# A change to a kernel

A Trainium2 kernel in raw Bass. Each change is traced through the code before it is run; then its result is given, and at the end why.

## The inputs

From the reference program:

~~~python
D_MODEL = 1024
BATCH = 1
SEQ = 256
DEPTH = 2
P_DIM = 256
D_FF = 2816
ML_HEADS = 4
ML_QK_DIM = 64
ML_V_DIM = 128
ML_CHUNK = 64
SW_Q_HEADS = 8
SW_KV_HEADS = 2
SW_HEAD_DIM = 64
WINDOW = 128
REL_BUCKETS = 32
REL_MAX_DIST = 128
EPS = 1e-6
ML_QK_W = ML_HEADS * ML_QK_DIM
ML_V_W = ML_HEADS * ML_V_DIM
SW_Q_W = SW_Q_HEADS * SW_HEAD_DIM
SW_KV_W = SW_KV_HEADS * SW_HEAD_DIM
SPLITS = (ML_QK_W, ML_QK_W, ML_V_W, ML_V_W, ML_HEADS, ML_HEADS, SW_Q_W, SW_KV_W, SW_KV_W, D_MODEL, D_MODEL)
D_IN = 2 * ML_QK_W + 2 * ML_V_W + 2 * ML_HEADS + SW_Q_W + 2 * SW_KV_W + 2 * D_MODEL
D_MIX = D_MODEL
D_CONV = D_MIX // 4
D_POOL = D_MIX // 4
D_ATTN = D_MIX // 2
N_HEADS = 4
HEAD_DIM = D_ATTN // (2 * N_HEADS)
V_DIM = 2 * HEAD_DIM
CONV_WIDTH = 31
POOL_WINDOWS = (2, 4, 8, 16)
N_POOL_GROUPS = len(POOL_WINDOWS)
POOL_GROUP_DIM = D_POOL // N_POOL_GROUPS
D_FF_2 = 256 * ((8 * D_MODEL // 3 + 255) // 256)
D_IN_2 = 2 * D_CONV + D_POOL + 3 * D_ATTN
Q_BLOCK = 128
def setup_inputs(seed=0):
    out = dict(first_inputs(seed))
    for name, value in second_inputs(seed + 1).items():
        if name != "x":
            out[name + "_2"] = value
    return out
def setup_inputs(seed=0):
    import zlib
    import numpy as np
    out = dict(_drawn_inputs(seed))
    spreads = {}
    factors = {'b_igate': 64.0,
     'q_norm': 5.946,
     'k_norm': 4.553,
     'sinks': 8.0,
     'ple_norm': 3.219,
     'ffn1_norm_2': 4.734,
     'mix_norm_2': 2.669,
     'conv_dw_bias_2': 4.148,
     'conv_ln_gain_2': 7.411,
     'conv_ln_bias_2': 7.102,
     'q_norm_2': 5.892,
     'k_norm_2': 5.709,
     'lambda_q1_2': 5.548,
     'lambda_k1_2': 3.854,
     'attn_subln_2': 5.222,
     'ffn2_norm_2': 6.426}
    for name, (base, spread) in spreads.items():
        noise = np.random.default_rng([zlib.crc32(name.encode()), seed]).standard_normal(out[name].shape)
        drawn = base * np.exp(spread * noise) if base else spread * noise
        out[name] = __import__('jax').numpy.asarray(drawn.astype(out[name].dtype))
    for name, factor in factors.items():
        out[name] = (out[name] * factor).astype(out[name].dtype)
    return out
~~~

## The kernel

This version passes the check below. Parts that the changes do not touch are left out, as marked.

~~~python
import math
from contextlib import ExitStack
import numpy as np
import concourse.bass as bass
from concourse import mybir
F32 = mybir.dt.float32
F32R = mybir.dt.float32r
BF16 = mybir.dt.bfloat16
ALU = mybir.AluOpType
ACT = mybir.ActivationFunctionType
AXX = mybir.AxisListType.X
P = 128
D = 1024
S = 256
# ... lines 15 to 17 left out
EPS = 1e-6
UC = 1024
NEG = -1.0e30
RAW_SLOTS = 4
W_SLOTS = 5
H_SLOTS = 8
LAST_H = [(NF - 2) % H_SLOTS, (NF - 1) % H_SLOTS]
AHEAD = W_SLOTS - 2
OUT2 = [2, 3, 0, 1, 4, 5, 6, 7]
BC1 = [("oln", 512), ("sink", 8), ("gb", 8)]
BC2 = [("post", 1024), ("lam", 256)]
AT_FIRST = [0, 1, 2, 3, 0, 1, 2, 3]
TO_FFN = [4, 5, 6, 7, 0, 1, 2, 3]
TO_MIX = [4, 5, 6, 7, 4, 5, 6, 7]
TO_GATE = [4, 5, 6, 7, 6, 7, 6, 7]
AFTER_GATE = [0, 2, 4, 5, 1, 3, 0, 2]
MIXED = [4, 6, 0, 2, 5, 7, 4, 6]
# ... lines 35 to 41 stand in the diff
    for name, n in items:
        out[name] = (at, at + n)
        at += n
    return out, at
def ffn_order():
    order = [("gu", 0, 0), ("gu", 1, 0), ("gu", 0, 1), ("gu", 1, 1)]
    for f in range(2, NF):
        order += [("gu", f, 0), ("gu", f, 1)]
        if f > 2:
            order.append(("o", f - 3, 0))
    return order + [("o", f, 0) for f in range(NF - 3, NF)]
SHARED = {
# ... lines 54 to 61 left out
    "squares": "ss key_a q_sq hA_sq q_sq2 k_sq2 val2_a",
    "exps": "pexp es em E mexp lam_a",
    "means": "norm_v q_v q2_v k2_v hA_v y_v",
# ... lines 65 to 70 left out
    "set": "cold half rb1 ones z_pad",
# ... lines 72 to 75 left out
class Signals:
# ... lines 77 to 83 left out
    def raised(self, event, key, by):
# ... lines 85 to 87 left out
        self.value[(event,) + key] = self.count[name]
        return s, by
    def up(self, name, *key):
        return self.raised(name, key, 1)
    def landed(self, name, *key):
        return self.raised(name, key, 16)
    def at(self, event, *key):
        s = self.sem(SEMAPHORE.get(event, event))
        return s, 1 if self.counting else self.value[(event,) + key]
# ... lines 97 to 109 left out
    def wait_ge(self, sem, value):
        if self.passed.get(sem.name, 0) < value:
            self.passed[sem.name] = value
            self.eng.wait_ge(sem, value)
def program(nc, d, out):
    ctx = ExitStack()
    with ctx:
        def sb(name, shape, dt=F32):
            return ctx.enter_context(nc.sbuf_tensor(name, shape, dt))
        signals = Signals(lambda name: ctx.enter_context(nc.semaphore(name)))
        up, at, landed = signals.up, signals.at, signals.landed
        raw = [sb(f"raw{i}", [P, UC]) for i in range(RAW_SLOTS)]
        whi = [sb(f"whi{i}", [P, UC], F32R) for i in range(W_SLOTS)]
        wlo = [sb(f"wlo{i}", [P, UC], F32R) for i in range(W_SLOTS)]
# ... lines 124 to 127 left out
        X = sb("X", [P, 2, D])
        junk = sb("junk", [P, D], BF16)
# ... lines 130 to 140 left out
        pb = [ctx.enter_context(nc.psum_tensor(f"pb{i}", [P, 512], F32)) for i in range(8)]
# ... lines 142 to 184 left out
        E = headed(part1("E"), 4)
# ... lines 186 to 194 left out
        post_gain, lam_rows = (part2("bc")[:, bc2[n][0]:bc2[n][1]] for n in ("post", "lam"))
# ... lines 196 to 207 left out
        def col(layer, name, n):
            key = (layer, name)
            if key not in columns:
                a = used_columns[layer]
                used_columns[layer] = a + n
                assert a + n <= 400
                columns[key] = st[:, layer % 2, a:a + n]
            return columns[key]
# ... lines 216 to 256 left out
        OB = [[0, 1], [2, 3]]
        WIDE = [(t, OB[t][n], n * 512, 512) for n in range(2) for t in range(2)]
        def ended(u, j):
            return at("used", u, j) if ("used", u, j) in signals.value else at("used", u)
        def x_event(n, t, h):
            return at("x", n, t, h)
        def tensor(pe, w):
            empties = {}
            def fill(b):
                if b in empties:
                    for event in empties[b] if isinstance(empties[b], list) else [empties[b]]:
                        w.wait_ge(*at(*event))
            def unit_job(u, j, jobs, job, lh, ll, parts, ready, begin, end):
                w.wait_ge(*at("lo", u))
                h, l = whi[u % W_SLOTS], wlo[u % W_SLOTS]
                t, bank, c0, n = job
                if begin:
                    fill(bank)
                o = pb[bank][:, 0:n]
                for i, (c, base) in enumerate(parts):
                    ready(c, t)
                    ah, al = lh[:, c, t * P:(t + 1) * P], ll[:, c, t * P:(t + 1) * P]
                    bh, bl = h[:, base + c0:base + c0 + n], l[:, base + c0:base + c0 + n]
                    done = i == len(parts) - 1
                    pe.matmul(o, ah, bh, start=begin and i == 0, stop=False)
                    pe.matmul(o, ah, bl, start=False, stop=False)
                    ins = pe.matmul(o, al, bh, start=False, stop=end and done)
                if j == jobs - 1:
                    ins.then_inc(*up("used", u))
                elif end:
                    ins.then_inc(*up("used", u, j))
            def unit(u, jobs, lh, ll, parts, ready, begin, end, at_job=None):
                for j, job in enumerate(jobs):
                    if at_job is not None:
                        at_job(j)
                    unit_job(u, j, len(jobs), job, lh, ll, parts, ready, begin, end)
            def x_ready(n):
                def ready(c, t):
                    w.wait_ge(*at("xl", n, c))
                return ready
            def turn_x(n, c):
                b = banks_of(n)[c]
                fill(b)
                for t in range(2):
                    w.wait_ge(*(x_event(n, t, c // 4) if n else at(f"xin{min(c // 2, 2)}")))
                    ins = pe.transpose(pb[b][:, t * P:(t + 1) * P], X[:, t, c * P:(c + 1) * P], ident[:, :])
                ins.then_inc(*up("xt", n, c))
                empties[b] = ("xl", n, c)
            def rest(n):
                for c in range(4, 8):
                    turn_x(n, c)
            def tail(u, lh, ll, chunks, ready, m):
                w.wait_ge(*at("lo", u + 1))
                for n, t in [(0, 0), (0, 1), (1, 0), (1, 1)] if m != LAST else [(0, 0), (1, 0), (0, 1), (1, 1)]:
# ... lines 311 to 316 stand in the diff
                        h, l = whi[(u + i) % W_SLOTS], wlo[(u + i) % W_SLOTS]
                        ah, al = lh[:, c, t * P:(t + 1) * P], ll[:, c, t * P:(t + 1) * P]
                        pe.matmul(o, ah, h[:, n * 512:n * 512 + 512], start=False, stop=False)
                        pe.matmul(o, ah, l[:, n * 512:n * 512 + 512], start=False, stop=False)
                        ins = pe.matmul(o, al, h[:, n * 512:n * 512 + 512], start=False, stop=i == 1)
                        if n == 1 and t == 1:
                            ins.then_inc(*up("used", u + i))
# ... lines 324 to 331 stand in the diff
                        fill(b + 1)
# ... lines 333 to 349 stand in the diff
                    ins.then_inc(*up("used", u))
                    empties[b], empties[b + 1] = ("gsum", s, f), ("usum", s, f)
                def turn_r():
                    w.wait_ge(*at("rcopy", n))
                    fill(3)
                    for t in range(2):
                        ins = pe.transpose(pb[3][:, t * P:(t + 1) * P], sbuf_h[:, 1, 1, t * P:(t + 1) * P], ident[:, :])
                    ins.then_inc(*up("rt", n))
                    empties[3] = ("rrow", n)
                def h_ready(f):
                    def ready(c, t):
                        w.wait_ge(*at("hl", s, f))
                    return ready
                def last_ready(c, t):
                    w.wait_ge(*at("hl", s, NF - 2 + (c - LAST_H[0])))
                for k, (kind, f, half) in enumerate(ffn_order()):
# ... lines 366 to 372 stand in the diff
                        w.wait_ge(*at("rb"))
                        w.wait_ge(*at("onehot"))
                        fill(0)
# ... lines 376 to 382 stand in the diff
                        tail(u, HTh, HTl, LAST_H, last_ready, m)
            def transposed(b, pieces, name, *key):
                fill(b)
                for i, piece in enumerate(pieces):
                    n = piece.shape[0]
                    ins = pe.transpose(pb[b][:, i * P:(i + 1) * P], piece, ident[0:n, 0:n])
                ins.then_inc(*up(name, *key))
            def mixer1(s, i, n, m, u0):
                def both(name, *key):
                    for t in range(2):
                        w.wait_ge(*at(name, i, t, *key))
# ... lines 394 to 402 left out
                def turn_gates(b):
                    gz, nlf = two(col(i, "gz", 16)), two(col(i, "nlf", 8))
                    w.wait_ge(*at("gate_v", i, "nlf"))
                    fill(b)
                    for t in range(2):
                        pe.transpose(pb[b][0:4, t * P:(t + 1) * P], gz[:, t, 0:4], ident[:, :])
                        ins = pe.transpose(pb[b][0:4, S + t * P:S + (t + 1) * P], nlf[:, t, :], ident[:, :])
                    ins.then_inc(*up("gate_p", i, "rows"))
                    empties[b] = [("gate_v", i, "arow")]
                def turn_rows(b):
                    w.wait_ge(*at("gate_v", i, "mrow"))
                    fill(b)
                    for j, row in enumerate((nrow, arow, mrow)):
                        for t in range(2):
                            ins = pe.transpose(pb[b][:, 8 * j + 4 * t:8 * j + 4 * t + 4], row[:, t * P:(t + 1) * P],
                                               ident[0:4, 0:4])
                    ins.then_inc(*up("gate_p", i, "cols"))
# ... lines 420 to 427 left out
                def logits(t, i0, bs):
# ... lines 429 to 433 left out
                    for par in range(2):
                        fill(bs[par])
                    for c in range(i0, i0 + per):
                        for par in range(2):
                            rows = slice(64 * par, 64 * par + 64)
                            g = (2 * c + par) // 4
                            ins = pe.matmul(pb[bs[par]][:, (c - i0) * nk:(c - i0 + 1) * nk],
                                            sqT[rows, c, t * P:(t + 1) * P], kT1[rows, g, 0:nk], start=True, stop=True)
                            if c == i0 + per - 1:
                                ins.then_inc(*up("win_p", i, t, i0, par))
# ... lines 444 to 454 left out
                def values(t, b):
# ... lines 456 to 459 left out
                    for g in range(2):
                        for k in range(t + 1):
                            for par in range(2):
# ... lines 463 to 465 left out
                                ins = pe.matmul(o, sv[:, k, g * 64:(g + 1) * 64], r, start=k == 0, stop=k == t)
                    ins.then_inc(*up("hbt", i, t))
# ... lines 468 to 483 left out
                def recall(t, h0, b):
# ... lines 485 to 489 left out
                    for h in (h0, h0 + 1):
                        o = pb[b][:, (h - h0) * 129:(h - h0) * 129 + 129]
                        ins = pe.matmul(o, E[:, h, t * P:(t + 1) * P], vx[:, 0, h, :], start=True, stop=t == 0)
                        if t == 1:
                            ins = pe.matmul(o, E[:, h, 256:384], vx[:, 1, h, :], start=False, stop=True)
                    ins.then_inc(*up("rec_p", i, t, h0))
# ... lines 496 to 514 left out
                def turn_mixed(c):
                    b = MIXED[c]
                    fill(b)
                    for t in range(2):
                        w.wait_ge(*at("m", i, t, c // 4))
                        ins = pe.transpose(pb[b][:, t * P:(t + 1) * P], gab[:, 1, t, c * P:(c + 1) * P], ident[:, :])
                    ins.then_inc(*up("mt", i, c))
# ... lines 522 to 718 left out
            def mixer2(s, i, n, m, u0):
# ... lines 720 to 741 left out
                def logits(t, h0, bs):
# ... lines 743 to 746 left out
                    for h in (h0, h0 + 1):
                        for c in range(2):
                            rows = slice(64 * c, 64 * c + 64)
                            ins = pe.matmul(pb[bs[c]][:, (h - h0) * S:(h - h0 + 1) * S],
# ... lines 751 to 761 left out
                def values(t, b):
# ... lines 763 to 767 left out
                    for h in range(4):
                        for c in range(2):
                            ins = pe.matmul(pb[b][:, h * P:(h + 1) * P], aT[:, t, (2 * h + c) * P:(2 * h + c + 1) * P],
# ... lines 771 to 777 left out
                def pooled(j, b):
# ... lines 779 to 782 left out
                    for g in (2 * j, 2 * j + 1):
                        for c in range(2):
                            for part in (uph, upl):
                                ins = pe.matmul(pb[b][0:64, (g % 2) * S:(g % 2 + 1) * S], part[:, c, g * 64:(g + 1) * 64],
# ... lines 787 to 790 left out
                def pool_groups(b):
# ... lines 792 to 795 left out
                    for g in range(4):
                        ins = pe.matmul(pb[b][64 * (g % 2):64 * (g % 2) + 64, (g // 2) * S:(g // 2 + 1) * S],
# ... lines 798 to 924 left out
        def scalar(act, w):
            in_junk = []
            def copy(o, i, scale=1.0):
                return act.activation(o, i, ACT.Copy, scale=scale)
# ... lines 929 to 936 left out
            def split_half(u, half):
                w.wait_ge(*at(f"half_in{2 * u + half}"))
                cut = slice(half * 512, half * 512 + 512)
                copy(whi[u][:, cut], raw[u][:, cut]).then_inc(*(up("hi", u) if half else up("hi", u, "a")))
            def step(u):
                split(u + AHEAD)
            def high_x(n, c):
                dst, _ = turned_into(n, c)
                w.wait_ge(*at("gcol"))
                if n == 11:
                    w.wait_ge(*at("pcol"))
                w.wait_ge(*at("xt", n, c))
                copy(dst, pb[banks_of(n)[c]][:, 0:S], gain_of(n)[:, c:c + 1]).then_inc(*up("xh", n, c))
# ... lines 950 to 1024 left out
            def mixer1(s, i, n, m, u0):
# ... lines 1026 to 1077 left out
                def turned_sq(h, b):
                    w.wait_ge(*at("hcol"))
                    w.wait_ge(*at("sqt_p", i, h))
                    copy(sqT[:, 2 * h:2 * h + 2, :].rearrange("p c t -> p (c t)"), pb[b][:, :], gq).then_inc(
# ... lines 1082 to 1085 left out
                def decay_exp(h):
                    w.wait_ge(*at("gate_v", i, "decay", h, 0))
                    w.wait_ge(*at("gate_v", i, "decay", h, 1))
                    act.activation(E[:, h, :], E[:, h, :], ACT.Exp, scale=-1.0).then_inc(*up("E", i, h))
# ... lines 1090 to 1093 left out
                def exp(t, h):
                    nm, den = col(i, f"nm{t}", 8), col(i, f"den{t}", 8)
                    w.wait_ge(*at("win_v", i, t, "nm"))
                    act.activation(pr_of[t][:, h, :], pr_of[t][:, h, :], ACT.Exp, bias=nm[:, h:h + 1],
                                   accum_out=den[:, h:h + 1]).then_inc(*up("pexp", i, t, h))
                def pr_copy(t, k, b):
                    w.wait_ge(*at("pt_p", i, t, k))
                    copy(flatT[t][:, k * 512:(k + 1) * 512], pb[b][:, :]).then_inc(*up("pt_a", i, t, k))
                def hA_squares(t):
                    w.wait_ge(*at("rec_v", i, t, "h", 0))
                    w.wait_ge(*at("rec_v", i, t, "h", 2))
                    w.wait_ge(*at("q_v", i, "ss"))
                    act.activation(tmp[:, t, :], qk[:, t, :], ACT.Square).then_inc(*up("hA_sq", i, t))
                def high_a(t, b):
                    w.wait_ge(*at("hat", i, t))
                    copy(HTh[:, 0:4, t * P:(t + 1) * P], four(pb[b][:, :])).then_inc(*up("hah", i, t))
                def high_b(t, b):
                    w.wait_ge(*at("hbt", i, t))
                    copy(HTh[:, 4:8, t * P:(t + 1) * P], four(pb[b][:, :])).then_inc(*up("hbh", i, t))
                def high_m(c):
                    w.wait_ge(*at("mt", i, c))
                    copy(XTh[:, c, :], pb[MIXED[c]][:, 0:S]).then_inc(*up("mh", i, c))
# ... lines 1116 to 1242 left out
            def gate(s, i, n, m, u0):
                for k in range(10):
# ... lines 1245 to 1252 left out
                    if k in (5, 9):
                        h = (k - 5) // 4
                        w.wait_ge(*at("r", n))
                        for t in range(2):
                            w.wait_ge(*ended(u0 + k, t))
                            act.activation(gab[:, 0, t, h * 512:(h + 1) * 512], pb[4 + 2 * h + t][:, :], ACT.Sigmoid,
                                           scale=r_of(n)[:, t:t + 1]).then_inc(*up("sg", i, t, h))
            def mixer2(s, i, n, m, u0):
# ... lines 1261 to 1265 left out
                def z_gate(t):
                    w.wait_ge(*at("r", n))
                    w.wait_ge(*ended(u0 + 3, t))
                    act.activation(tmp[:, t, 0:256], pb[t][:, 256:512], ACT.Sigmoid,
                                   scale=r_of(n)[:, t:t + 1]).then_inc(*up("zsig", i, t))
                def conv_in(b):
                    w.wait_ge(*at("pair", i, "z"))
                    w.wait_ge(*at("z_pad"))
                    copy(zp[:, :, 15:271], pb[b][:, :].rearrange("p (c t) -> p c t", c=2)).then_inc(*up("zp", i))
                def tap(j):
# ... lines 1276 to 1278 left out
                    if j == 0:
                        act.activation(acc[:, 1, :], s1, ACT.Identity, scale=w1, bias=cw[:, 63:64]).then_inc(
                            *up("tap_a", i, j))
                    else:
                        if j > TAP_SLOTS:
                            w.wait_ge(*at("tap_p", i, j - TAP_SLOTS))
                        copy(taps[:, j % TAP_SLOTS, :], s1, w1).then_inc(*up("tap_a", i, j))
                def squares(name, t, k, b0):
                    w.wait_ge(*at("r", n))
                    w.wait_ge(*ended(u0 + k, t))
                    if name == "k":
                        w.wait_ge(*at("q2_v", i, "ss"))
                    act.activation(tmp2[:, t, :], pb[b0 + t][:, :], ACT.Square,
                                   scale=r_of(n)[:, t:t + 1]).then_inc(*up(name + "_sq2", i, t))
                def turned(name, dst, gain, h, b):
                    w.wait_ge(*at("hcol"))
                    w.wait_ge(*at(name + "t", i, h))
                    copy(dst[:, 2 * h:2 * h + 2, :].rearrange("p c t -> p (c t)"), pb[b][:, :], gain).then_inc(
# ... lines 1297 to 1305 left out
                def pool_high(c, b):
                    w.wait_ge(*at("pool_p", i, "y"))
                    copy(HTh[:, 2 + c, :], pb[b][:, c * S:(c + 1) * S], (gp0, gp1)[c]).then_inc(*up("pool_h", i, c))
                def exp(t, j):
                    nm, den = col(i, f"nm{t}", 8), col(i, f"den{t}", 8)
                    w.wait_ge(*at("map_v", i, t, "n"))
                    act.activation(pr2[:, t, j, :], pr2[:, t, j, :], ACT.Exp, bias=nm[:, j:j + 1],
                                   accum_out=den[:, j:j + 1]).then_inc(*up("mexp", i, t, j))
                def turned_maps(t, h0, b):
                    w.wait_ge(*at("at_p", i, t, h0))
                    copy(aT[:, t, (h0 // 2) * 512:(h0 // 2 + 1) * 512], pb[b][:, :]).then_inc(*up("aT", i, t, h0))
                def value_squares(t, b):
                    w.wait_ge(*at("val2_p", i, t))
                    w.wait_ge(*at("k2_v", i, "ss"))
                    act.activation(tmp2[:, t, :], pb[b][:, :], ACT.Square).then_inc(*up("val2_a", i, t))
# ... lines 1321 to 1324 left out
                def conv_high():
                    for c in range(2):
                        w.wait_ge(*at("conv_a", i, "yc", c))
                    copy(HTh[:, 0:2, :], yc).then_inc(*up("conv_h", i))
                def high_y(t, b):
                    w.wait_ge(*at("yt", i, t))
                    copy(HTh[:, 4:8, t * P:(t + 1) * P], four(pb[b][:, :]), gs).then_inc(*up("yh", i, t))
# ... lines 1332 to 1430 left out
                split(u0 + 18 + AHEAD)
                split(u0 + 20 + AHEAD)
                high_y(0, 6)
                split(u0 + 21 + AHEAD)
                high_y(1, 7)
                split(u0 + 23 + AHEAD)
                split(u0 + 22 + AHEAD)
                split(u0 + 24 + AHEAD)
# ... lines 1439 to 1450 stand in the diff
            split(3)
            for s, (kind, layer, n, m, u0) in enumerate(stages):
                if kind == "ffn":
                    ffn(s, layer, n, m, u0)
                elif kind == "mixer1":
                    mixer1(s, layer, n, m, u0)
                elif kind == "gate":
# ... lines 1458 to 1477 stand in the diff
                    return
                w.wait_ge(*at("hi", u))
                c = cols[u]
                dve.tensor_tensor(wlo[u % W_SLOTS][:, 0:c], raw[u % RAW_SLOTS][:, 0:c],
                                  whi[u % W_SLOTS][:, 0:c].bitcast(F32), ALU.subtract).then_inc(*up("lo", u))
            def split_half(u, half):
                w.wait_ge(*(at("hi", u) if half else at("hi", u, "a")))
                cut = slice(half * 512, half * 512 + 512)
                dve.tensor_tensor(wlo[u][:, cut], raw[u][:, cut], whi[u][:, cut].bitcast(F32), ALU.subtract).then_inc(
                    *(up("lo", u) if half else up("lo", u, "a")))
            def step(u):
                split(u + AHEAD)
            def axpy(o, a, s, b, op0, op1):
                return dve.scalar_tensor_tensor(out=o, in0=a, scalar=s, in1=b, op0=op0, op1=op1)
            def low_x(n, c):
                hi, lo = turned_into(n, c)
                w.wait_ge(*at("gcol"))
                w.wait_ge(*at("xh", n, c))
                axpy(lo, pb[banks_of(n)[c]][:, 0:S], gain_of(n)[:, c:c + 1], hi.bitcast(F32), ALU.mult,
                     ALU.subtract).then_inc(*up("xl", n, c))
            def mean(ss, v, count, extra, name, *key):
                dve.tensor_scalar(v, ss, 1.0 / (count * extra * extra), EPS / (extra * extra), ALU.mult,
                                  ALU.add).then_inc(*up(name, *key))
            def mean_x(n):
                layer = layer_of(n)
                for t in range(2):
                    w.wait_ge(*at("ss", n, "r", t))
                v = col(3, "v11", 2) if n == 11 else col(layer, f"v{n}", 2)
                mean(col(layer, f"ss{n}", 2), v, D, 1.0, "norm_v", n)
            def rest(n):
                for c in range(4, 8):
                    low_x(n, c)
                if n == 11:
                    w.wait_ge(*at("ss", n, "post", 1))
                    mean(col(3, "ss_post", 2), col(3, "v_post", 2), D, 1.0, "norm_v", n, "post")
                    after_post(n)
                else:
                    mean_x(n)
            def after_post(n):
                r = col(3, f"r_post{n}", 2)
                w.wait_ge(*at("post_r", n))
                w.wait_ge(*at("bc2", 2))
                for t in range(2):
# ... lines 1521 to 1554 stand in the diff
                def add(t, h):
                    xs = X[:, t, h * 512:(h + 1) * 512]
                    w.wait_ge(*(at("used", u) if (t, h) == (1, 1) else at("used", u, 2 * h + t)))
                    axpy(xs, pb[OB[t][h]][:, :], factor[t], xs, ALU.mult, ALU.add).then_inc(*up("x", m, t, h))
                add(0, 0)
                add(1, 0)
                add(0, 1)
                for c in range(4):
                    low_x(m, c)
                add(1, 1)
            def ffn(s, i, n, m, u0):
                r_rows = sbuf_h[:, 0, 1, :]
                def summed(f):
                    b = 4 + 2 * (f % 2)
                    w.wait_ge(*at("used", u0 + order.index(("gu", f, 1))))
                    if f > 2:
                        w.wait_ge(*at("mul", s, f - 3))
                    for j, name in enumerate(("gsum", "usum")):
                        dve.tensor_reduce(sums_of(f)[:, j, :], pb[b + j][:, :].rearrange("p (s t) -> p t s", s=2), AXX,
                                          ALU.add).then_inc(*up(name, s, f))
# ... lines 1575 to 1591 left out
                for k, (kind, f, half) in enumerate(order):
# ... lines 1593 to 1610 left out
                    elif k == 6:
# ... lines 1612 to 1618 left out
                    elif half == 1 and f > 2:
# ... lines 1620 to 1623 left out
                    elif k > 6 and order[k - 1][2] == 1:
# ... lines 1625 to 1637 left out
            def mixer1(s, i, n, m, u0):
# ... lines 1639 to 1641 left out
                def gate_z(t):
# ... lines 1643 to 1645 left out
                    axpy(two(gz)[:, t, :], pb[2 + t][:, 0:8], r_of(n)[:, t:t + 1], gate_bias, ALU.mult,
                         ALU.add).then_inc(*up("gate_v", i, "gz", t))
# ... lines 1648 to 1652 left out
                def gate_one():
                    w.wait_ge(*at("gate_a", i, "exp"))
                    dve.tensor_scalar(e1, e1, 1.0, None, ALU.add).then_inc(*up("gate_v", i, "1+e"))
                def gate_log():
                    w.wait_ge(*at("gate_a", i, "ln"))
                    w.wait_ge(*at("gate_v", i, "mx"))
                    dve.tensor_tensor(nlf, e1, mx, ALU.add).then_inc(*up("gate_v", i, "nlf"))
                def gate_sum(b):
                    w.wait_ge(*at("gate_p", i, "rows"))
                    w.wait_ge(*at("one_row"))
                    dve.tensor_tensor_scan(nrow, one_row, pb[b][0:4, S:2 * S], 0.0, ALU.mult, ALU.add).then_inc(
                        *up("gate_v", i, "nrow"))
                def gate_add(b):
                    w.wait_ge(*at("gate_v", i, "nrow"))
                    dve.tensor_tensor(arow, pb[b][0:4, 0:S], nrow, ALU.add).then_inc(*up("gate_v", i, "arow"))
# ... lines 1668 to 1683 left out
                def key_sum():
                    w.wait_ge(*at("key_a", i))
                    dve.tensor_reduce(ssk.rearrange("p (t g) -> p t g", t=2),
                                      sk2.rearrange("p t (g e) -> p t g e", e=64), AXX, ALU.add).then_inc(
                        *up("key_v", i, "ss"))
                def key_mean():
                    w.wait_ge(*at("key_v", i, "ss"))
# ... lines 1691 to 1696 left out
                def q_sum():
                    for t in range(2):
                        w.wait_ge(*at("q_sq", i, t))
                    dve.tensor_reduce(ssq, tmp.rearrange("p t (h e) -> p (t h) e", e=64), AXX, ALU.add).then_inc(
                        *up("q_v", i, "ss"))
                def q_mean():
                    w.wait_ge(*at("q_v", i, "ss"))
# ... lines 1704 to 1710 left out
                def logits(t, i0, par, b):
# ... lines 1712 to 1716 left out
                    dve.tensor_tensor(pr_of[t][:, h0:h0 + per, :], pb[b][:, :].rearrange("p (h j) -> p h j", h=per),
                                      bias[:, h0:h0 + per, j0:256], ALU.add).then_inc(*up("logit", i, t, i0, par))
# ... lines 1719 to 1736 left out
                def window_sum(t):
# ... lines 1738 to 1741 left out
                    dve.tensor_tensor(den, den, col(i, f"es{t}", 8), ALU.add).then_inc(*up("win_v", i, t, "den"))
# ... lines 1743 to 1758 left out
                def recall_abs(t):
# ... lines 1760 to 1762 left out
                    axpy(dn, dn, -1.0, dn, ALU.mult, ALU.max).then_inc(*up("rec_v", i, t, "abs"))
# ... lines 1764 to 1778 left out
                def hA_sum(t):
                    w.wait_ge(*at("hA_sq", i, t))
                    dve.tensor_reduce(col(i, f"ssA{t}", 4), headed(tmp[:, t, :], 4), AXX, ALU.add).then_inc(
                        *up("hA_v", i, t, "ss"))
                def hA_mean(t):
                    w.wait_ge(*at("hA_v", i, t, "ss"))
# ... lines 1785 to 1821 left out
                def gated_b(t, h):
# ... lines 1823 to 1825 left out
                    dve.tensor_tensor(gs, gs, pb[4 + OB[t][h]][:, :], ALU.mult).then_inc(*up("b", i, t, h))
                def mix(t, h):
# ... lines 1828 to 1830 left out
                    dve.tensor_tensor(gs, gs, gab[:, 0, t, h * 512:(h + 1) * 512], ALU.add).then_inc(*up("m", i, t, h))
# ... lines 1832 to 2000 left out
            def gate(s, i, n, m, u0):
                for k in range(10):
# ... lines 2003 to 2011 left out
                    if k in (5, 9):
                        h = (k - 5) // 4
                        for t in range(2):
# ... lines 2015 to 2017 left out
                            dve.tensor_tensor(o, o, pb[OB[t][h]][:, :], ALU.mult).then_inc(*up("pg", i, t, h))
                            w.wait_ge(*at("pg", i, t, h))
                            dve.tensor_tensor(xs, xs, o, ALU.add).then_inc(*up("x", m, t, h))
            def mixer2(s, i, n, m, u0):
# ... lines 2022 to 2029 left out
                def lam_sum():
                    w.wait_ge(*at("lam_v", i, "mul"))
                    dve.tensor_reduce(s2, col(i, "pl", 128).rearrange("p (a e) -> p a e", a=2), AXX,
                                      ALU.add).then_inc(*up("lam_v", i, "sum"))
# ... lines 2034 to 2036 left out
                def lam_out():
                    w.wait_ge(*at("lam_v", i, "sub"))
                    dve.tensor_scalar(nl, nl, -lam0(i), None, ALU.add).then_inc(*up("lam_v", i, "n"))
# ... lines 2040 to 2043 left out
                def tap(j):
                    s0, w0 = zp[:, 0, j:j + S], cw[:, j:j + 1]
                    if j == 0:
                        w.wait_ge(*at("zp", i))
                        w.wait_ge(*at("cw", i))
                        dve.tensor_scalar(acc[:, 0, :], s0, w0, cw[:, 62:63], ALU.mult, ALU.add).then_inc(
                            *up("tap_v", i, j))
                    else:
                        w.wait_ge(*at("tap_v", i, j - 1))
                        axpy(acc[:, 0, :], s0, w0, acc[:, 0, :], ALU.mult, ALU.add).then_inc(*up("tap_v", i, j))
                def head_sum(name):
                    for t in range(2):
                        w.wait_ge(*at(name + "_sq2", i, t))
                    dve.tensor_reduce(col(i, "ss_" + name, 16), tmp2.rearrange("p t (h e) -> p (t h) e", e=64), AXX,
                                      ALU.add).then_inc(*up(name + "2_v", i, "ss"))
                def head_mean(name):
                    w.wait_ge(*at(name + "2_v", i, "ss"))
# ... lines 2061 to 2068 left out
                def biased(t, h, c, b):
# ... lines 2070 to 2072 left out
                    dve.tensor_tensor_reduce(pr2[:, t, j, :], pb[b][:, (h % 2) * S:(h % 2 + 1) * S], slope[:, h, t, :],
                                             1.0, NEG, ALU.add, ALU.max, col(i, f"m{t}", 8)[:, j:j + 1]).then_inc(
# ... lines 2075 to 2096 left out
                def difference(t, h):
                    w.wait_ge(*at("rec2_v", i, t, "lam"))
                    axpy(pr2[:, t, h, :], pr2[:, t, 4 + h, :], col(i, f"rec{t}", 8)[:, 4 + h:5 + h], pr2[:, t, h, :],
                         ALU.mult, ALU.add).then_inc(*up("diff", i, t, h))
                def y_sum(t):
                    w.wait_ge(*at("val2_a", i, t))
                    dve.tensor_reduce(col(i, f"ssy{t}", 4), headed(tmp2[:, t, :], 4), AXX, ALU.add).then_inc(
                        *up("y_v", i, t, 0))
                def y_scale(t, j):
                    ss = col(i, f"ssy{t}", 4)
                    w.wait_ge(*at("y_v", i, t, j))
                    dve.tensor_tensor(ss, ss, col(i, f"rec{t}", 8)[:, 0:4], ALU.mult).then_inc(*up("y_v", i, t, j + 1))
# ... lines 2109 to 2145 left out
                def conv_var():
                    w.wait_ge(*at("conv_v", i, "mv", 0))
                    w.wait_ge(*at("conv_v", i, "mv", 1))
                    dve.tensor_scalar(col(i, "v_conv", 2), mean_var.rearrange("p (t j) -> p t j", j=2)[:, :, 1], 1.0,
                                      EPS, ALU.mult, ALU.add).then_inc(*up("conv_v", i, "v"))
# ... lines 2151 to 2285 left out
                y_root(1)
                y_out(1, 5)
                low_y(0, 6)
                split(u0 + 20 + AHEAD)
                low_y(1, 7)
                split(u0 + 21 + AHEAD)
                split(u0 + 23 + AHEAD)
                split(u0 + 22 + AHEAD)
# ... lines 2294 to 2302 stand in the diff
            split(3)
            for s, (kind, layer, n, m, u0) in enumerate(stages):
                if kind == "ffn":
                    if n == 8:
                        w.wait_ge(*at("postc"))
                        w.wait_ge(*at("gcol"))
                        dve.tensor_tensor(pcol[:, :], gcol[:, 11 * KD:12 * KD], postc[:, :], ALU.mult).then_inc(
                            *up("pcol"))
                    ffn(s, layer, n, m, u0)
                elif kind == "mixer1":
                    mixer1(s, layer, n, m, u0)
                elif kind == "gate":
# ... lines 2315 to 2317 left out
        def gpsimd(pool, w):
            before = []
            def one(event, *key):
                if before:
                    w.wait_ge(*at(*before[-1]))
                before.append((event,) + key)
                return up(event, *key)
            def load(name, dst, src, *key):
                pool.dma_start(dst, src).then_inc(*landed(name, *key))
            def root(v, r, n, after, name, *key):
                w.wait_ge(*at(*after))
                w.wait_ge(*at("half"))
                done = one(name, *key)
                pool.tensor_tensor(r, v, cst[:, 0:1].to_broadcast([P, n]), ALU.pow).then_inc(*done)
            def norm_root(n):
                layer = layer_of(n)
                if n == 11:
                    root(col(3, "v_post", 2), col(3, "r_post11", 2), 2, ("norm_v", n, "post"), "post_r", n)
                    root(col(3, "v11", 2), col(3, "r11x", 2), 2, ("norm_v", n), "r11", n)
                    done = one("r", n)
                    pool.tensor_tensor(r_of(n), col(3, "r_post11", 2), col(3, "r11x", 2), ALU.mult).then_inc(*done)
                else:
                    root(col(layer, f"v{n}", 2), r_of(n), 2, ("norm_v", n), "r", n)
# ... lines 2341 to 2392 left out
            def mixer2(s, i, n, m):
                def add_tap(j):
# ... lines 2395 to 2397 left out
                    pool.tensor_tensor(acc[:, 1, :], acc[:, 1, :], taps[:, j % TAP_SLOTS, :], ALU.add).then_inc(*done)
# ... lines 2399 to 2451 left out
            done = one("half")
# ... lines 2453 to 2457 left out
            w.wait_ge(*at("xin2"))
# ... lines 2459 to 2462 left out
            for s, (kind, layer, n, m, u0) in enumerate(stages):
# ... lines 2464 to 2476 left out
                        small_inputs2(3)
                elif kind == "mixer1":
                    mixer1(s, layer, n, m)
                elif kind == "gate":
                    norm_root(n)
                else:
                    mixer2(s, layer, n, m)
            for t in range(2):
# ... lines 2485 to 2497 stand in the diff
                c = cols[u]
                sp.dma_start(raw[u % RAW_SLOTS][:, 0:c], d["W"][u, :, 0:c]).then_inc(
                    *landed(f"raw{u % RAW_SLOTS}", u))
# ... lines 2501 to 2507 stand in the diff
            engine(Count(), Count())
        signals.emit()
        block = ctx.enter_context(nc.Block())
        @block.tensor
        def _(eng):
            tensor(eng, Once(eng))
        @block.vector
        def _(eng):
# ... lines 2516 to 2525 left out
def bucket(dist):
    half = 16
    dd = np.maximum(dist, 0)
    large = half + (np.log(np.maximum(dd, 1) / half) / np.log(128 / half) * half).astype(np.int32)
    return np.where(dd < half, dd, np.minimum(large, 31)).astype(np.int32)
def constants():
# ... lines 2532 to 2545 left out
    for g, w in enumerate((2, 4, 8, 16)):
        for t in range(S):
            lo, hi = max(t - w // 2, 0), min(t + w // 2, S)
            Pg[g, lo:hi, t] = 1.0
            Pg[g, t, t] -= f(hi - lo)
            rn[:, g // 2, (g % 2) * S + t] = f(1.0) / f(hi - lo)
# ... lines 2552 to 2556 left out
def layout(a):
# ... lines 2558 to 2560 left out
    def group(w, kper):
        for k0 in range(0, w.shape[0] // P, kper):
            units.append(rows(w, 0, w.shape[1], k0, kper).reshape(P, -1))
    def ffn(wg, wu, wo):
        for kind, f, half in ffn_order():
            c0 = P * f
            if kind == "gu":
                u = np.stack([rows(wg, c0, c0 + P, 4 * half, 4), rows(wu, c0, c0 + P, 4 * half, 4)], 2)
                units.append(u.reshape(P, -1))
# ... lines 2570 to 2654 left out
~~~

## The check

Each version is built for the chip and then run in the instruction-level simulator with its race detector on. The run must end, and the outputs must be finite and agree with the reference within bounds. A version can fail by a data race, a semaphore race, a deadlock, NaN or inf, wrong values, a read of memory that it has not written, or a refusal by the build. The simulator fills memory that was never written with NaN and refuses most reads of bytes that still belong to an earlier tile.

## Change 1, to the kernel above

~~~diff
--- before.py
+++ after.py
@@ -35,7 +35,8 @@
 PLACE = [0, 1, 6, 7, 2, 3, 4, 5]
 IN_X = list(range(KD))
 LAST = 14
-WARM_UP = (8, 5)
+WARM_UP = (8, 2)
+LAST_X = [(0, 0, 512), (0, 512, 1024), (1, 0, 512), (1, 512, 768), (1, 768, 1024)]
 TAP_SLOTS = 8
 def spans(items):
     out, at = {}, 0
@@ -311,6 +312,9 @@
                     if n == 1 and t == 1 and m != LAST:
                         for c in range(4):
                             turn_x(m, c)
+                    if m == LAST and (n, t) == (1, 1):
+                        last_quarters(u, lh, ll, chunks, ready)
+                        continue
                     o = pb[OB[t][n]][:, :]
                     for i, c in enumerate(chunks):
                         ready(c, t)
@@ -324,8 +328,23 @@
                         elif i == 1:
                             ins.then_inc(*up("used", u + 1, 2 * n + t))
                     empties[OB[t][n]] = ("x", m, t, n)
+            def last_quarters(u, lh, ll, chunks, ready):
+                fill(4)
+                for q in (2, 3):
+                    o, cut = pb[OB[1][1] if q == 2 else 4][:, 0:256], slice(256 * q, 256 * q + 256)
+                    for i, c in enumerate(chunks):
+                        ready(c, 1)
+                        h, l = whi[(u + i) % W_SLOTS][:, cut], wlo[(u + i) % W_SLOTS][:, cut]
+                        ah, al = lh[:, c, P:2 * P], ll[:, c, P:2 * P]
+                        pe.matmul(o, ah, h, start=q == 3 and i == 0, stop=False)
+                        pe.matmul(o, ah, l, start=False, stop=False)
+                        ins = pe.matmul(o, al, h, start=False, stop=i == 1)
+                        if q == 3:
+                            ins.then_inc(*up("used", u + i))
+                        elif i == 1:
+                            ins.then_inc(*up("used", u + 1, 3))
             def ffn(s, n, m, u0):
-                def gate_up(u, f, half):
+                def gate_up(u, f, half, between=None):
                     b = 4 + 2 * (f % 2)
                     if half == 0:
                         fill(b)
@@ -333,17 +352,24 @@
                     h, l = whi[u % W_SLOTS], wlo[u % W_SLOTS]
                     for i in range(4):
                         c = 4 * half + i
-                        if u < 2 and i == 2:
+                        if (u, i) in ((0, 1), (1, 2)):
                             for later in ((2, 3), (4, 5, 6, 7))[u]:
                                 turn_x(0, later)
-                        w.wait_ge(*(at("lo", u, "a") if u < 2 and i < 2 else at("lo", u)))
+                        if u < 2:
+                            w.wait_ge(*(at("hi", u, "a") if i < 2 else at("hi", u)))
+                        else:
+                            w.wait_ge(*at("lo", u))
                         w.wait_ge(*at("xl", n, c))
                         xs = XT[:, c, :, :].rearrange("p s t -> p (s t)")
                         for j in range(2):
                             k = 256 * i + 128 * j
                             pe.matmul(pb[b + j][:, :], h[:, k:k + P], xs, start=c == 0, stop=False)
+                    if between is not None:
+                        between()
                     for i in range(4):
                         c = 4 * half + i
+                        if u < 2:
+                            w.wait_ge(*(at("lo", u, "a") if i < 2 else at("lo", u)))
                         for j in range(2):
                             k = 256 * i + 128 * j
                             ins = pe.matmul(pb[b + j][:, 0:S], l[:, k:k + P], XT[:, c, 0, :], start=False, stop=c == KD - 1)
@@ -366,7 +392,7 @@
                     u = u0 + k
                     if k == 1 and n:
                         rest(n)
-                    if k == 6:
+                    if k == 6 and n != 11:
                         turn_r()
                     if (n, k) == (0, 4):
                         w.wait_ge(*at("rb1"))
@@ -376,7 +402,7 @@
                         pe.matmul(pb[0][0:8, 0:384], rbT, onehot, start=True, stop=True).then_inc(*up("brow"))
                         empties[0] = ("brow_out",)
                     if kind == "gu":
-                        gate_up(u, f, half)
+                        gate_up(u, f, half, turn_r if (n, k) == (11, 6) else None)
                     elif f < NF - 2:
                         unit(u, WIDE, HTh, HTl, [(f % H_SLOTS, 0)], h_ready(f), f == 0, False)
                     elif f == NF - 2:
@@ -1439,12 +1465,19 @@
                 split(u0 + 25 + AHEAD)
                 first_four(m)
             act.dma_start(ident[:, :], d["ident"]).then_inc(*landed("ident"))
+            act.dma_start(X[:, :, 256:512], d["x"][:, :, 256:512]).then_inc(*landed("xin1"))
             act.dma_start(gcol[:, :], d["gcol"]).then_inc(*landed("gcol"))
+            act.dma_start(X[:, :, 512:1024], d["x"][:, :, 512:1024]).then_inc(*landed("xin2"))
             w.wait_ge(*at("half"))
             act.activation(warm[:, :], cst[:, 0:1], ACT.Silu).then_inc(*up("warm"))
-            for c in range(4):
-                high_x(0, c)
-                split_half(c // 2, c % 2)
+            high_x(0, 0)
+            split_half(0, 0)
+            high_x(0, 1)
+            split_half(0, 1)
+            high_x(0, 2)
+            high_x(0, 3)
+            split_half(1, 0)
+            split_half(1, 1)
             split(2)
             for c in range(4, 8):
                 high_x(0, c)
@@ -1458,20 +1491,19 @@
                     gate(s, layer, n, m, u0)
                 else:
                     mixer2(s, layer, n, m, u0)
-            ends = col(3, "ss_end", 4)
-            for t in range(2):
-                for h in range(2):
-                    w.wait_ge(*at("x", LAST, t, h))
-                    w.wait_ge(*at("ss", *in_junk[-1]))
-                    in_junk.append((LAST, t, h))
-                    act.activation(junk[:, 0:512], X[:, t, h * 512:(h + 1) * 512], ACT.Square, scale=1.0 / 32.0,
-                                   accum_out=ends[:, 2 * t + h:2 * t + h + 1]).then_inc(*up("ss", LAST, t, h))
+            ends = col(3, "ss_end", 5)
+            for j, (t, a, z) in enumerate(LAST_X):
+                w.wait_ge(*at("x", LAST, t, a))
+                w.wait_ge(*at("ss", *in_junk[-1]))
+                in_junk.append((LAST, t, a))
+                act.activation(junk[:, 0:z - a], X[:, t, a:z], ACT.Square, scale=1.0 / 32.0,
+                               accum_out=ends[:, j:j + 1]).then_inc(*up("ss", LAST, t, a))
             r_end = col(3, "r_end", 2)
             w.wait_ge(*at("post_r", LAST, 1))
-            w.wait_ge(*at("x_gain", 1, 0))
-            copy(y[:, 1, 0:512], y[:, 1, 0:512], r_end[:, 1:2]).then_inc(*up("out_a"))
+            w.wait_ge(*at("x_gain", 1, 768))
+            copy(y[:, 1, 768:1024], y[:, 1, 768:1024], r_end[:, 1:2]).then_inc(*up("out_a"))
             w.wait_ge(*at("out_a"))
-            act.dma_start(out[P:2 * P, 0:512], y[:, 1, 0:512]).then_inc(*landed("out_last"))
+            act.dma_start(out[P:2 * P, 768:1024], y[:, 1, 768:1024]).then_inc(*landed("out_last"))
         def vector(dve, w):
             def split(u):
                 if u >= n_units:
@@ -1521,34 +1553,46 @@
                     axpy(X[:, t, :], X[:, t, :], r[:, t:t + 1], post_gain, ALU.mult, ALU.mult).then_inc(
                         *up("x_post", t))
             def last_into_x(u, factor):
-                ends, v_end, r_end = col(3, "ss_end", 4), col(3, "v_end", 2), col(3, "r_end", 2)
-                def mean_of(t):
-                    for h in range(2):
-                        w.wait_ge(*at("ss", LAST, t, h))
-                    axpy(v_end[:, t:t + 1], ends[:, 2 * t:2 * t + 1], EPS, ends[:, 2 * t + 1:2 * t + 2], ALU.add,
-                         ALU.add).then_inc(*up("norm_v", LAST, t))
+                ends, v_end, r_end = col(3, "ss_end", 5), col(3, "v_end", 2), col(3, "r_end", 2)
+                def add(t, a, z):
+                    o = pb[4][:, 0:256] if a == 768 else pb[OB[t][a // 512]][:, :]
+                    if a == 768:
+                        w.wait_ge(*at("x", LAST, 1, 512))
+                    w.wait_ge(*(at("used", u) if a == 768 else at("used", u, 3 if a == 512 and t else 2 * (a // 512) + t)))
+                    axpy(X[:, t, a:z], o, factor[t], X[:, t, a:z], ALU.mult, ALU.add).then_inc(*up("x", LAST, t, a))
+                def gain(t, a, z):
+                    w.wait_ge(*at("x", LAST, t, a))
+                    dve.tensor_tensor(y[:, t, a:z], X[:, t, a:z], post_gain[:, a:z], ALU.mult).then_inc(
+                        *up("x_gain", t, a))
+                def mean_of(t, j):
+                    w.wait_ge(*at("ss", LAST, t, 512))
+                    name, key = ("norm_v", (LAST, 0)) if t == 0 else ("end_sum", ())
+                    axpy(v_end[:, t:t + 1], ends[:, j:j + 1], EPS, ends[:, j + 1:j + 2], ALU.add, ALU.add).then_inc(
+                        *up(name, *key))
                 w.wait_ge(*at("bc2", 3))
-                for t in range(2):
-                    for h in range(2):
-                        cut = slice(h * 512, (h + 1) * 512)
-                        w.wait_ge(*(at("used", u) if (t, h) == (1, 1) else at("used", u, 2 * h + t)))
-                        axpy(X[:, t, cut], pb[OB[t][h]][:, :], factor[t], X[:, t, cut], ALU.mult, ALU.add).then_inc(
-                            *up("x", LAST, t, h))
-                        if (t, h) == (1, 0):
-                            mean_of(0)
-                        if (t, h) != (1, 1):
-                            w.wait_ge(*at("x", LAST, t, h))
-                            dve.tensor_tensor(y[:, t, cut], X[:, t, cut], post_gain[:, cut], ALU.mult).then_inc(
-                                *up("x_gain", t, h))
+                add(0, 0, 512)
+                gain(0, 0, 512)
+                add(0, 512, 1024)
+                gain(0, 512, 1024)
+                add(1, 0, 512)
+                mean_of(0, 0)
+                gain(1, 0, 512)
+                add(1, 512, 1024)
+                gain(1, 512, 768)
+                add(1, 768, 1024)
+                mean_of(1, 2)
                 w.wait_ge(*at("post_r", LAST, 0))
-                for h in range(2):
-                    w.wait_ge(*at("x_gain", 0, h))
+                for a in (0, 512):
+                    w.wait_ge(*at("x_gain", 0, a))
                 dve.tensor_scalar(y[:, 0, :], y[:, 0, :], r_end[:, 0:1], None, ALU.mult).then_inc(*up("out_v", 0))
-                mean_of(1)
+                w.wait_ge(*at("ss", LAST, 1, 768))
+                w.wait_ge(*at("end_sum"))
+                dve.tensor_tensor(v_end[:, 1:2], v_end[:, 1:2], ends[:, 4:5], ALU.add).then_inc(*up("norm_v", LAST, 1))
+                gain(1, 768, 1024)
                 w.wait_ge(*at("post_r", LAST, 1))
-                w.wait_ge(*at("x", LAST, 1, 1))
-                axpy(y[:, 1, 512:1024], X[:, 1, 512:1024], r_end[:, 1:2], post_gain[:, 512:1024], ALU.mult,
-                     ALU.mult).then_inc(*up("out_v", 1))
+                for a in (0, 512):
+                    w.wait_ge(*at("x_gain", 1, a))
+                dve.tensor_scalar(y[:, 1, 0:768], y[:, 1, 0:768], r_end[:, 1:2], None, ALU.mult).then_inc(*up("out_v", 1))
             def into_x(u, factor, m):
                 if m == LAST:
                     return last_into_x(u, factor)
@@ -2294,9 +2338,14 @@
                 split(u0 + 24 + AHEAD)
                 split(u0 + 25 + AHEAD)
                 into_x(u0 + 25, [1.0, 1.0], m)
-            for c in range(4):
-                low_x(0, c)
-                split_half(c // 2, c % 2)
+            low_x(0, 0)
+            low_x(0, 1)
+            split_half(0, 0)
+            low_x(0, 2)
+            low_x(0, 3)
+            split_half(0, 1)
+            split_half(1, 0)
+            split_half(1, 1)
             split(2)
             for c in range(4, 8):
                 low_x(0, c)
@@ -2485,13 +2534,11 @@
                 root(col(3, "v_end", 2)[:, t:t + 1], col(3, "r_end", 2)[:, t:t + 1], 1, ("norm_v", LAST, t), "post_r",
                      LAST, t)
         def sync(sp, w):
+            sp.dma_start(X[:, :, 0:256], d["x"][:, :, 0:256]).then_inc(*landed("xin0"))
             for u in range(2):
-                c = 256 * u
-                sp.dma_start(X[:, :, c:c + 256], d["x"][:, :, c:c + 256]).then_inc(*landed(f"xin{u}"))
                 for half in range(2):
                     cut = slice(half * 512, half * 512 + 512)
                     sp.dma_start(raw[u][:, cut], d["W"][u, :, cut]).then_inc(*landed(f"half_in{2 * u + half}"))
-            sp.dma_start(X[:, :, 512:1024], d["x"][:, :, 512:1024]).then_inc(*landed("xin2"))
             for u in range(2, n_units):
                 if u >= RAW_SLOTS:
                     w.wait_ge(*at("lo", u - RAW_SLOTS))
@@ -2501,7 +2548,7 @@
             w.wait_ge(*at("out_v", 0))
             sp.dma_start(out[0:P, :], y[:, 0, :]).then_inc(*landed("out", 0))
             w.wait_ge(*at("out_v", 1))
-            sp.dma_start(out[P:2 * P, 512:1024], y[:, 1, 512:1024]).then_inc(*landed("out", 1))
+            sp.dma_start(out[P:2 * P, 0:768], y[:, 1, 0:768]).then_inc(*landed("out", 1))
             w.wait_ge(*at("out_last"))
             w.wait_ge(*at("out", 1))
         for engine in (tensor, scalar, vector, gpsimd, sync):
~~~

### Trace

1. Hunks in order.
   - WARM_UP becomes (8, 2) and LAST_X is added.
   - `tail` sends (n,t)=(1,1) of m==LAST to `last_quarters`, which uses bank OB[1][1]=3 and bank 4.
   - `gate_up` gets hi waits, an earlier `turn_x` and a `between` hook.
   - For n==11, `turn_r` moves inside k=6.
   - Scalar: X loads xin1/xin2 are issued there, the first splits are reordered, and the end squares run over five pieces.
   - Vector: new `last_into_x`, a reordered start, and a new event `end_sum`.
   - gpsimd: no printed line changes. Sync: only xin0 remains, and the last store is columns 0:768.

2. Opening DMAs. X columns 0:256 raise xin0 on sync, 256:512 raise xin1 on scalar, 512:1024 raise xin2 on scalar. Together they cover 0..1023 once. `turn_x(0,c)` waits `xin{min(c//2,2)}`: c=0,1 gives xin0, c=2,3 gives xin1, c=4..7 gives xin2. Each event has its own name and one DMA of 16. The Trainium skill's DMA page says only the full 16 proves that the data has landed, and that is the value waited for. The two scalar issues precede `w.wait_ge(*at("half"))`, so they depend on nothing. gpsimd's `xin2` wait is therefore met.

3. Could the start cycle? Scalar runs xh0, hi(0,a), xh1, hi(0), xh2, xh3, hi(1,a), hi(1). Vector runs xl0, xl1, lo(0,a), xl2, xl3, lo(0), lo(1,a), lo(1). Tensor, u=0: i=0 waits hi(0,a) and xl0, both reachable once chunks 0 and 1 are turned (their call sits in left-out lines). At i=1 it turns chunks 2 and 3 into banks 2 and 3, and only then waits xl1. Scalar's xh2 needs xt2, which needs only i=0 and xin1. Vector's lo(0) follows xl3, and tensor needs it only in the second loop. At u=1 (f=1, half=0) chunks 4..7 are turned at i=2 into banks 0..3; `fill` waits xl0..xl3, all done. There is no cycle.

4. Does a high-part read outrun its write? h columns are 256*i+128*j. i=0,1 stay below 512 and are covered by hi(u,"a"); i=2,3 are covered by hi(u). The second loop reads l with lo(u,"a") for i<2, then lo(u). The last chunk of each loop is covered as well. XT is guarded by xl, which follows xh. For u>=2 the `lo` wait stands as before.

5. `turn_r` at n==11. The order is k=6 -> ("gu",3,0), bank b=6. Tensor now passes fill(6), fill(7), lo(u0+6) and xl(11,0..3) before `turn_r`. fill(6) and fill(7) wait gsum(s,1) and usum(s,1). `summed(1)` needs only used(u0+3), as f=1 skips the mul wait. lo(u0+6) comes from step(3). Could vector wait for rt before summed(1)? The calls before and at k==6 are in left-out lines, so this is not closed. Units 0..5 are finished by tensor before it, so data alone does not force a cycle. Bank 3 is free of output accumulation until k=8, and its next `fill(3)` waits rrow. The transposes use bank 3 while groups stay open in 6 and 7; the has_written bits are cleared per bank and quadrant, so those groups keep theirs.

6. `last_quarters`. fill(4) waits gsum(s,20), because NF=22 makes f=20 the last user of bank 4 (f=21 uses 6 and 7). q=2: bank 3 columns 0:256, weight columns 512:768, start False, continuing the sum of f=0..19. q=3: bank 4 columns 0:256, weight columns 768:1024, start only at i=0. Is the earlier sum for 768:1024 lost? It sits in bank 3 columns 256:512, and `add(1, 512, 1024)` reads all of bank 3. `add(1, 768, 1024)` then adds bank 4 to the same X columns after waiting x(LAST,1,512). The two parts together give the whole product, each scaled by factor[1].

7. Signals of the tail. Tensor raises used(u+1,0), used(u+1,2), used(u+1,1), used(u+1,3), used(u), used(u+1). Vector's formula gives 0 for (0,0), 2 for (0,512), 1 for (1,0), 3 for (1,512), and the whole unit for 768. The order matches. While vector reads bank 3, tensor writes bank 4, so there is no shared bank × quadrant; vector reads bank 4 only after the last matmul. `empties[OB[t][n]] = ("x", m, t, n)` stores keys such as ("x",14,0,1) that nobody raises now. The only later fill is fill(4), whose entry is gsum, so no lookup of them happens.

8. Squares. LAST_X entries j=0..4 wait x(LAST,t,a) for (0,0), (0,512), (1,0), (1,512), (1,768), and all five keys are raised by `add`. Piece 3 reads X[1,512:768] while vector may be adding into 768:1024; the bytes are disjoint. Each square waits for the previous one before reusing junk. `mean_of(0, 0)` uses columns 0 and 1 after ss(LAST,0,512), which is above column 0's count. `mean_of(1, 2)` uses 2 and 3 after ss(LAST,1,512). Column 4 is added after ss(LAST,1,768) and `end_sum`, which covers the same-engine read of v_end. EPS enters once. The Vector page's warning about a same-engine read-after-write is answered by that wait.

9. Could ss, post_r and vector block each other? post_r(LAST,0) follows norm_v(LAST,0), raised before vector waits for it. norm_v(LAST,1) depends on scalar's fifth square, which depends on the already issued add at 768. gpsimd then raises post_r(LAST,1). Scalar's `x_gain 1,768` is raised before vector waits for post_r(LAST,1). Nothing circles.

10. Output. y[1,0:512] and y[1,512:768] come from gains; y[1,768:1024] from the fifth x_gain. Vector scales 0:768 after x_gain(1,512), scalar scales 768:1024 after x_gain(1,768). Stores cover 0:768 after out_v 1 and 768:1024 after out_a. The final wait on out(1) counts both sync stores, and out_last is waited on too.

11. Resources. `ss_end` grows by one column against the 400 assert, and one semaphore may be added; neither total can be formed. Uses of WARM_UP are left out; its new value only lowers one number. y's backing storage is left out, so an alias under y[1,512:768], now written before the last matmuls end, cannot be ruled out from the print. The new operands are one PSUM input or SBUF only on vector, and 256-wide slices inside one bank on tensor.

12. Weighing: every printed dependency closes. The riskiest new access is bank 4 for the last quarter, closed by `fill(4)` and by the `used` wait for a == 768. What remains is the unseen vector order around k=6, a possible deadlock, and y's storage. The forecast is a pass.

Verdict before the run: it passes the check (chance of passing: 85 in 100).

### Result

The version passed the check. It also gave the right result on a Trainium2 chip.

## Why change 1 passed

A near version failed with a data race:

~~~text
PsumBankConflict: PSUM bank conflict (core 0): DVE READ(pb3) and the earlier PE WRITE(pb3) both use PSUM bank 3, partitions 0-31, and nothing orders them: the earlier instruction is PE instruction #10621 and engine DVE is only synchronized with PE instructions through #10615.
Prior Instruction I-12238 :  PE Matmult out=[dt.float32@pb3_set+256:[[512, 128], [1, 256]]] in=[dt.float32r@whi3_set+768:[[1024, 128], [1, 256]], dt.float32r@HTl_set+1408:[[2048, 128], [1, 128]]] start_tensor_calc=False stop_tensor_calc=True tile_size=(128, 128) tile_position=(0, 0)  update:S[s_used]++1
[cut]
~~~

From that version to this one:

~~~diff
--- before.py
+++ after.py
@@ -330,13 +330,14 @@
                     empties[OB[t][n]] = ("x", m, t, n)
             def last_quarters(u, lh, ll, chunks, ready):
+                fill(4)
                 for q in (2, 3):
-                    o, cut = pb[OB[1][1]][:, 256 * q - 512:256 * q - 256], slice(256 * q, 256 * q + 256)
+                    o, cut = pb[OB[1][1] if q == 2 else 4][:, 0:256], slice(256 * q, 256 * q + 256)
                     for i, c in enumerate(chunks):
                         ready(c, 1)
                         h, l = whi[(u + i) % W_SLOTS][:, cut], wlo[(u + i) % W_SLOTS][:, cut]
                         ah, al = lh[:, c, P:2 * P], ll[:, c, P:2 * P]
-                        pe.matmul(o, ah, h, start=False, stop=False)
+                        pe.matmul(o, ah, h, start=q == 3 and i == 0, stop=False)
                         pe.matmul(o, ah, l, start=False, stop=False)
-                        ins = pe.matmul(o, al, h, start=False, stop=q == 3 and i == 1)
+                        ins = pe.matmul(o, al, h, start=False, stop=i == 1)
                         if q == 3:
                             ins.then_inc(*up("used", u + i))
@@ -1555,5 +1556,7 @@
                 ends, v_end, r_end = col(3, "ss_end", 5), col(3, "v_end", 2), col(3, "r_end", 2)
                 def add(t, a, z):
-                    o = pb[OB[t][a // 512]][:, a % 512:a % 512 + z - a]
+                    o = pb[4][:, 0:256] if a == 768 else pb[OB[t][a // 512]][:, :]
+                    if a == 768:
+                        w.wait_ge(*at("x", LAST, 1, 512))
                     w.wait_ge(*(at("used", u) if a == 768 else at("used", u, 3 if a == 512 and t else 2 * (a // 512) + t)))
                     axpy(X[:, t, a:z], o, factor[t], X[:, t, a:z], ALU.mult, ALU.add).then_inc(*up("x", LAST, t, a))
@@ -1575,5 +1578,5 @@
                 mean_of(0, 0)
                 gain(1, 0, 512)
-                add(1, 512, 768)
+                add(1, 512, 1024)
                 gain(1, 512, 768)
                 add(1, 768, 1024)
~~~

The fragile place is the final (n, t) = (1, 1) output, now finished in two quarters so that DVE can start early. In the near version both quarters lay in `pb[OB[1][1]]`, bank 3. DVE's `add(1, 512, 768)` waited only for `at("used", u, 3)`, raised at the end of q=2, while PE went on writing columns 256:512 of the same bank.

The message fits: DVE was synchronized through #10615, and the named write #10621 is six later. Six is 2 chunks × 3 matmuls, so it is the last one of q=3 (`pb3_set+256`, `whi3_set+768`). Disjoint columns do not help: the message and the Trainium skill's PSUM page both forbid two engines on one bank × quadrant unordered.

Here q=3 goes to bank 4, after `fill(4)` and with `start=q == 3 and i == 0`. DVE reads all of bank 3 in `add(1, 512, 1024)` once q=2 is done, keeping the earlier sum of columns 768:1024. `add(1, 768, 1024)` waits for that add and for the last matmul, then adds bank 4. Both adds scale by `factor[1]`, so the parts make the whole product.

The trace in hindsight. Steps 6 and 7 decided it: the q=3 product goes to bank 4, the older part of columns 768:1024 is still picked up from bank 3, and no bank is read by DVE while PE writes it. Steps 5 and 11 left doubts on omitted lines: the vector calls around k == 6, and the storage behind `y`. The pass settles both for the simulator, and the correct chip result agrees; the column total for `ss_end` and the semaphore count also fitted. Step 3 rested on omitted lines for where chunks 0 and 1 are turned.

To carry over. When a PSUM result is split so that another engine can read the first part early, check that the matmuls still to come, where nothing orders them after that read, write a different bank (or at least a different quadrant), and that any partial sum already in the old bank is still added exactly once.
